# A change to a kernel

A Trainium2 kernel in raw Bass. Each change is traced through the code before it is run; then its result is given, and at the end why.

## The inputs

From the reference program:

~~~python
D_MODEL = 1024
BATCH = 1
SEQ = 512
DEPTH = 2
CTX_LEN = 256
GRID_W = 64
BLOCK = 128
WINDOW = 128
ROPE_BASE = 10000.0
EPS = 1e-6
N_MOD = 6
D_FF = 4 * D_MODEL
A_HEADS = 4
A_HEAD_DIM = D_MODEL // 8
A_WIDTH = A_HEADS * A_HEAD_DIM
A_GATES = 4 * A_HEADS
B_HEADS = 8
B_KV_HEADS = 2
B_HEAD_DIM = D_MODEL // 16
B_WIDTH = B_HEADS * B_HEAD_DIM
B_KV_WIDTH = B_KV_HEADS * B_HEAD_DIM
AB_IN = 4 * A_WIDTH + A_GATES + B_WIDTH + 2 * B_KV_WIDTH
AB_OUT = A_WIDTH + B_WIDTH
C_HEADS = 8
C_KV_HEADS = 2
C_HEAD_DIM = D_MODEL // 8
C_WIDTH = C_HEADS * C_HEAD_DIM
C_KV_WIDTH = C_KV_HEADS * C_HEAD_DIM
C_IN = C_WIDTH + 2 * C_KV_WIDTH
D_MIX = D_MODEL
HEAD_DIM = 64
A_WIDTH_2 = A_HEADS * HEAD_DIM
A_CHUNK = 128
B_DK = 64
B_DV = 64
B_WIDTH_2 = B_HEADS * B_DV
B_CONV = 4
B_CHUNK = 64
C_HEADS_2 = 4
C_DK = 32
C_DV = 64
C_KEY = C_HEADS_2 * C_DK
C_WIDTH_2 = C_HEADS_2 * C_DV
C_RANK = 16
C_TAU = 16.0
C_CHUNK = 64
D_FF_2 = 2816
ALPHA = (2.0 * DEPTH) ** 0.25
EPS_2 = 1e-5
def setup_inputs(seed=0):
    out = dict(first_inputs(seed))
    for name, value in second_inputs(seed + 1).items():
        if name != "x":
            out[name + "_2"] = value
    return out
def setup_inputs(seed=0):
    import zlib
    import numpy as np
    out = dict(_drawn_inputs(seed))
    spreads = {}
    factors = {'norm1_g': 3.129,
     'mlstm_norm_g': 8.0,
     'swa_q_norm_g': 8.0,
     'swa_k_norm_g': 8.0,
     'swa_sink': 8.0,
     'c_q_norm_g': 8.0,
     'c_k_norm_g': 8.0,
     'sgu_ln_g_2': 8.0,
     'sgu_ln_b_2': 57.543,
     'sgu_b_2': 3.502,
     'gdn_norm_g_2': 2.838,
     'gla_gate_b_2': 8.0,
     'gla_norm_g_2': 5.131}
    for name, (base, spread) in spreads.items():
        noise = np.random.default_rng([zlib.crc32(name.encode()), seed]).standard_normal(out[name].shape)
        drawn = base * np.exp(spread * noise) if base else spread * noise
        out[name] = __import__('jax').numpy.asarray(drawn.astype(out[name].dtype))
    for name, factor in factors.items():
        out[name] = (out[name] * factor).astype(out[name].dtype)
    return out
~~~

## The kernel

This version passes the check below. Parts that the changes do not touch are left out, as marked.

~~~python
from contextlib import ExitStack
import numpy as np
import concourse.bass as bass
from concourse import mybir
F32 = mybir.dt.float32
F32R = mybir.dt.float32r
ALU = mybir.AluOpType
ACT = mybir.ActivationFunctionType
AX = mybir.AxisListType.X
P = 128
D = 1024
KD = D // P
# ... lines 13 to 23 left out
ALL = [(0, 384), (384, 768)]
LAT = [(256, 768)]
# ... lines 26 to 28 left out
VECS = [("c", 8), ("c_ctx", 8), ("ada_b", 96), ("norm1_g", 16), ("norm2_g", 16), ("mlstm_g", 4),
# ... lines 30 to 32 left out
        ("gla_gb", 2), ("gla_g", 2), ("eps1", 1), ("eps2", 1), ("epsl", 1), ("one", 1)]
# ... lines 34 to 45 left out
    at, out = 0, {}
# ... lines 47 to 53 left out
def consts():
# ... lines 55 to 75 left out
    return [np.concatenate([np.asarray(a[n], np.float32) for n, _ in group], 1) for group in (SHARED, FIRST, SECOND)]
# ... lines 77 to 90 left out
def mlp_stream(up, down, ff, parts, first):
    s, n = [], ff // P // parts
    for q in range(parts):
# ... lines 94 to 106 left out
def stream():
# ... lines 108 to 121 left out
    for l in range(2):
        for f in ("f", None, "g"):
            if f is None:
# ... lines 125 to 130 left out
            else:
                s += mlp_stream([f"{f}1_{l}", f"{f}3_{l}"], f"{f}2_{l}", FF2, PARTS[2], 2)
# ... lines 133 to 136 left out
class Signal:
    def __init__(self, sem):
        self.sem = sem
        self.seen = {}
    def at(self, who, k):
        return self.seen.get(who, 0) + k + 1
    def advance(self, who, n):
        self.seen[who] = self.seen.get(who, 0) + n
# ... lines 145 to 147 left out
class Out:
    def __init__(self, bank, ready, who, freed, reuse):
        self.bank, self.ready, self.who, self.freed, self.reuse = bank, ready, who, freed, reuse
class Banks:
# ... lines 152 to 154 left out
    def take(self, who):
        bank = self.first + self.n % (8 - self.first)
        self.n += 1
        self.done[who] += 1
        out = Out(bank, self.n, who, self.done[who], self.user[bank])
        self.user[bank] = (who, self.done[who])
        return out
def program(nc, xT_d, vec_d, shared_d, first_d, second_d, gup_d, sguw_d, sgub_d, crow_d, ada_d, w_d, out_d):
    with ExitStack() as ctx:
        def sb(name, cols):
            return ctx.enter_context(nc.sbuf_tensor(name, [P, cols], F32))
# ... lines 166 to 171 left out
        XH = ctx.enter_context(nc.sbuf_tensor("XH", [P, 2 * KD, TOK], F32))
        X, H = XH[:, 0:KD, :], XH[:, KD:2 * KD, :]
# ... lines 174 to 181 left out
        mods = ctx.enter_context(nc.sbuf_tensor("mods", [P, 2, 2, 48], F32))
        amul = ctx.enter_context(nc.sbuf_tensor("amul", [P, 2, 2, 2, 8], F32))
# ... lines 184 to 186 left out
        def V(name, i=0, n=1):
            return vec[:, VOFF[name][0] + i:VOFF[name][0] + i + n]
# ... lines 189 to 223 left out
        norm_ready = signal("normed_ready")
# ... lines 225 to 228 left out
        first_high = signal("first_slice_high_part_by_act")
# ... lines 230 to 280 left out
        def sq_buf(t, m, lo, hi):
            if t["sums"] == "mean":
# ... lines 283 to 287 left out
        def row_sums_pe(pe, t):
            if t["sums"] == "mean":
# ... lines 290 to 307 left out
            tile_acc.advance("pe", (KD - 2) * n)
            tile_sq.advance("pe", KD * n)
        def roots_table():
            nc.scalar.preload_act_table_set("natural_log_exp_and_others")
        def squares_act(act, t):
# ... lines 313 to 315 left out
            if t["sums"] == "mean":
# ... lines 317 to 324 left out
        def square_sums(dve, t, ms):
# ... lines 326 to 333 left out
            if KD - 2 in ms:
                tile_sq.advance("dve", n * KD)
                tile_acc.advance("dve", n * (KD - 2))
        def sums_ahead_dve(dve, t):
            m = t["m"]
            if t["sums"] == "squares":
# ... lines 340 to 342 left out
            if m == KD - 3:
# ... lines 344 to 346 left out
                nc.vector.tensor_scalar(mean[:], PS[:, 1, :], 2.0 / D, None, ALU.mult).then_inc(first_used.sem, 1)
                dve.wait_ge(first_used.sem, first_used.next("dve"))
                for k in range(m):
                    nc.vector.tensor_tensor(sq_buf(t, k, lo, hi), X[:, k, lo:hi], mean[:], ALU.subtract).then_inc(mean_used.sem, 1)
            if m == KD - 1:
                square_sums(dve, t, [KD - 2])
        def sums_dve(dve, t):
            m = t["m"]
            if t["sums"] == "squares":
# ... lines 356 to 367 left out
            if m >= KD - 3:
                nc.vector.tensor_tensor(sq_buf(t, m, lo, hi), X[:, m, lo:hi], mean[:], ALU.subtract).then_inc(mean_used.sem, 1)
# ... lines 370 to 373 left out
        def first_slice_pe(pe, unit):
            weights = [split_tiles(pe, t["n"]) for t in unit]
            pe.wait_ge(first_high.sem, first_high.next("pe", unit[0]["high_first"]))
            for t, (w_hi, w_lo, _) in zip(unit, weights):
                for o, (lo, hi) in zip(t["outs"], t["segs"]):
                    if o.reuse:
                        pe.wait_ge(evac[o.reuse[0]].sem, o.reuse[1])
                    for w in (w_hi, w_lo):
                        pe.matmul(PS[:, o.bank, 0:hi - lo], w[:, 0, :], t["rhs"](0, lo, hi)[0], start=(w is w_hi), stop=False)
            pe.wait_ge(unit[0]["input_ready"][0].sem, unit[0]["input_ready"][1][0])
            for t, (w_hi, w_lo, last_of_slab) in zip(unit, weights):
                for o, (lo, hi) in zip(t["outs"], t["segs"]):
                    ins = pe.matmul(PS[:, o.bank, 0:hi - lo], w_hi[:, 0, :], t["rhs"](0, lo, hi)[1], start=False, stop=False)
                if last_of_slab:
                    used_up(ins)
        def gemm_pe(pe, tiles):
            at = 0
            while at < len(tiles):
# ... lines 392 to 396 left out
                for k in range(1 if "high_first" in unit[0] else 0, kt):
                    if k in unit[0].get("beside_pe_at", {}):
                        unit[0]["beside_pe_at"][k](pe)
                    if k == 0 and unit[0].get("sums") == "mean" and unit[0]["m"] == KD - 3:
# ... lines 401 to 403 left out
                    for t in unit:
                        w_hi, w_lo, last_of_slab = split_tiles(pe, t["n"])
                        for o, (lo, hi) in zip(t["outs"], t["segs"]):
# ... lines 407 to 409 left out
                            for j, (w, x) in enumerate(((w_hi, x_hi), (w_hi, x_lo), (w_lo, x_hi))):
                                flags = dict(start=(k == 0 and j == 0), stop=(k == kt - 1 and j == 2))
                                if t["mode"] == "F":
                                    ins = pe.matmul(PS[:, o.bank, 0:hi - lo], w[:, 0, :], x, **flags)
                                else:
                                    ins = pe.matmul(PS[:, o.bank, 0:t["n"] * P], x, w.rearrange("p a b -> p (a b)"), **flags)
                            if k == kt - 1:
                                ins.then_inc(mm_done.sem, 1)
                        if last_of_slab:
                            if k == kt - 1:
                                Weights.used.append((mm_done, t["outs"][-1].ready))
                            else:
                                used_up(ins)
                if "beside_pe" in unit[-1]:
                    unit[-1]["beside_pe"](pe)
# ... lines 425 to 433 stand in the diff
            for t in tiles[:n]:
                t["last_slab"] = tiles[n - 1]["last_slab"]
            return tiles
        ada_loaded = [signal(f"ada_half_loaded{i}") for i in range(ADA_SLOTS)]
        ada_used = signal("ada_half_used")
        def ada_slot(n):
            return (rstd, mean, ada_extra)[n % ADA_SLOTS]
        def ada_fetch(pool):
            for n in range(2 * len(ADA_LATER)):
                if n == 0:
                    pool.wait_ge(affine_done.sem, KD * len(ALL))
                if n == 48:
                    pool.wait_ge(affine_done.sem, 2 * KD * len(ALL))
# ... lines 447 to 466 left out
        def ada_close(dve, l, lo, hi):
            dve.wait_ge(ada_used.sem, 2 * ADA_LATER.index((l, hi - 1)) + 2)
            step = ada_col(l, lo + 1, 0) - ada_col(l, lo, 0)
            for s in range(step // 2):
                at, out = ada_col(l, lo, s), mods[:, l, s, lo:hi]
                parts = [small[:, at + f:at + f + step * (hi - lo - 1) + 1:step] for f in range(2)]
                v_link(dve, nc.vector.tensor_tensor(out, parts[0], parts[1], ALU.add))
                v_link(dve, nc.vector.tensor_tensor(out, out, V("ada_b", 48 * l + lo, hi - lo), ALU.add))
# ... lines 475 to 478 left out
        def gain(l, s, n):
            g = V("norm1_g" if n == 0 else "norm2_g", 8 * l, 8)
            return nc.vector.scalar_tensor_tensor(out=amul[:, l, s, n, :], in0=mods[:, l, s, 24 * n + 8:24 * n + 16],
# ... lines 482 to 486 left out
        def gemm_evac(eng, who, tiles):
            for i, t in enumerate(tiles + [dict(late=None), dict(late=None)]):
# ... lines 489 to 496 left out
                if who == "act" and "sums" in t:
                    squares_act(eng, t)
                if who == "dve":
# ... lines 500 to 506 left out
                    if "sums" in t:
                        sums_ahead_dve(eng, t)
                for o, (lo, hi) in zip(t["outs"], t["segs"]):
                    if o.who == who:
                        eng.wait_ge(mm_done.sem, o.ready)
                        width = hi - lo if t["mode"] == "F" else t["n"] * P
                        t["ev"](eng, PS[:, o.bank, 0:width], lo, hi).then_inc(evac[who].sem, 1)
                    if who == "dve" and t["post"]:
                        t["post"](eng, o, lo, hi)
                if who == "dve" and "sums" in t:
# ... lines 517 to 523 left out
        def ftile(rhs, segs, who, ev, kt=KD, post=None, late=None):
            return dict(mode="F", n=1, kt=kt, segs=segs, rhs=rhs, ev=ev, post=post, late=late, outs=[banks.take(who) for _ in segs],
                        last_slab=planned(kt))
        def ttile(rhs, toks, n, who, ev):
            return dict(mode="T", n=n, kt=KD, segs=[(P * t, P * t + P) for t in toks], rhs=rhs, ev=ev, post=None, late=None,
                        outs=[banks.take(who) for _ in toks], last_slab=planned(KD, n))
# ... lines 530 to 535 left out
        def xhi(second, k, lo, hi):
            return XHI2[:, k, lo - CTX:hi - CTX] if second else XHI[:, k, lo:hi]
# ... lines 538 to 541 left out
        def split_tiles_of(segs, first=0):
# ... lines 543 to 546 left out
        def split_input(dve, src, second, k, lo, hi):
            x, x_hi = src[:, k, lo:hi], xhi(second, k, lo, hi)
            high_part(x_hi, x).then_inc(xhi_ready.sem, 1)
            dve.wait_ge(xhi_ready.sem, xhi_ready.next("dve"))
            low_part(dve, src, second, k, lo, hi)
        def low_part(dve, src, second, k, lo, hi):
            nc.vector.tensor_tensor(H_r[:, k, lo:hi], src[:, k, lo:hi], xhi(second, k, lo, hi).bitcast(F32), ALU.subtract).then_inc(xlo_ready.sem, 1)
# ... lines 554 to 556 left out
        def split_dve(src, second, segs, first=0):
            def fn(dve):
                for k in range(first, KD):
                    for lo, hi in segs:
                        split_input(dve, src, second, k, lo, hi)
                    split_ahead(dve, k, 3)
            return fn
        def copy_act(dst, scale=1.0):
            def ev(eng, ps, lo, hi):
                return nc.scalar.activation(dst(lo, hi), ps, ACT.Copy, scale=scale)
# ... lines 567 to 573 left out
        def norm_beside(group, mat, scale, gain, rotate, turn, done=None):
            def pe_fn(pe):
                for j, (src, sq, o) in enumerate(group):
# ... lines 577 to 580 left out
                    bn_sum.advance("pe", 1)
            def act_fn(act):
                nc.scalar.preload_act_table_set("natural_log")
                for j, (src, sq, o) in enumerate(group):
                    act.wait_ge(bn_sum.sem, bn_sum.next("act"))
                    ins = nc.scalar.activation(sq, PS[:, j, 0:src.shape[-1]], ACT.Ln, bias=V("eps1"), scale=scale)
                roots_table()
                a_link(act, ins)
                for src, sq, o in group:
                    nc.scalar.activation(sq, sq, ACT.Exp, scale=-0.5).then_inc(bn_std.sem, 1)
# ... lines 591 to 619 left out
        mean, mean_r = with_rounded("mean", [P, 512])
        ada_extra = sb("ada_extra", 512)
        silu_ctx = sb("silu_ctx", D)
        silu_rows = (con2[:, FIRST_AT["cos128"]:FIRST_AT["cos128"] + D], silu_ctx[:])
        def root(i):
            return mean if i == 1 else rstd
        def norm_act(act, segs, eps, centred, affine, last):
            inverse_roots(act, segs, eps, centred)
            scaled_act(act, segs, affine, None if last else centred)
        def scaled_act(act, segs, affine, second=None):
            for k in range(KD):
                if k in (1, 4):
# ... lines 632 to 638 stand in the diff
            def log(i):
                lo, hi = segs[i]
                if centred:
                    return nc.scalar.activation(rstd[:], rstd[:], ACT.Ln, bias=V(eps))
                return nc.scalar.activation(root(i)[:, 0:hi - lo], PS[:, i, 0:hi - lo], ACT.Ln, bias=V(eps), scale=1.0 / D)
            def power(i):
                r = root(i)[:, 0:segs[i][1] - segs[i][0]]
                nc.scalar.activation(r, r, ACT.Exp, scale=-0.5).then_inc(std_ready.sem, 1)
            if centred:
                sum_ready.advance("act", 2)
# ... lines 649 to 673 left out
            for k in range(1, KD):
                for i, (lo, hi) in enumerate(segs):
                    dve.wait_ge(sq_ready.sem, sq_ready.at("dve", k * n + i))
                    if k >= 2:
                        dve.wait_ge(first_acc.sem, first_acc.at("dve", (k - 2) * n + i))
                    nc.vector.tensor_tensor(tmp_sq[:, 0, lo:hi], tmp_sq[:, 0, lo:hi], tmp_sq[:, k, lo:hi], ALU.add).then_inc(first_acc.sem, 1)
        def first_norm_dve(dve, segs):
            split_up_to(dve, RAW_SLABS + 1)
            for k in range(KD):
                for lo, hi in segs:
# ... lines 684 to 690 stand in the diff
            if centred:
                dve.wait_ge(sum_ready.sem, sum_ready.next("dve"))
                v_link(dve, nc.vector.scalar_tensor_tensor(out=scratch[:], in0=PS[:, 1, :], scalar=1.0 / D, in1=ada_extra[:],
                                                           op0=ALU.mult, op1=ALU.subtract))
                v_link(dve, nc.vector.tensor_tensor(scratch[:], scratch[:], scratch[:], ALU.mult))
                dve.wait_ge(sum_ready.sem, sum_ready.next("dve"))
                nc.vector.scalar_tensor_tensor(out=rstd[:], in0=PS[:, 0, :], scalar=1.0 / D, in1=scratch[:],
                                               op0=ALU.mult, op1=ALU.subtract).then_inc(var_ready.sem, 1)
                v_link(dve, nc.vector.scalar_tensor_tensor(out=mean[:], in0=PS[:, 1, :], scalar=1.0 / D, in1=ada_extra[:],
                                                           op0=ALU.mult, op1=ALU.add))
                for k in range(3):
                    ins = centre(k)
                v_link(dve, ins)
            else:
                sum_ready.advance("dve", len(segs))
            dve.wait_ge(std_ready.sem, std_ready.next("dve", len(segs)))
            def split(k, lo, hi):
                if last:
                    return
                dve.wait_ge(affine_done.sem, affine_done.next("dve"))
                if k == 0:
                    dve.wait_ge(first_high.sem, first_high.next("dve"))
                    low_part(dve, X if centred else H, centred, k, lo, hi)
                else:
                    split_input(dve, X if centred else H, centred, k, lo, hi)
                if hi == TOK:
                    split_ahead(dve, k, 3)
            parts = [(k, i) for k in range(KD) for i in range(len(segs))]
            lag = 1 if centred else 2
            for n, (k, i) in enumerate(parts):
                lo, hi = segs[i]
                if centred and k >= 3:
# ... lines 723 to 732 stand in the diff
                for s, a, b in streams(lo, hi):
                    ins = nc.scalar.activation(into(a, b) if into else H[:, k, a:b], H[:, k, a:b], ACT.Identity,
                                               bias=mods[:, l, s, 24 * n + k:24 * n + k + 1], scale=amul[:, l, s, n, k:k + 1])
                return ins
            return affine
        def layer_norm_affine(name, l):
            def affine(act, k, lo, hi, into=None):
                return nc.scalar.activation(into(lo, hi) if into else X[:, k, lo:hi], H[:, k, lo:hi], ACT.Identity, bias=V(name + "_b", 8 * l + k),
                                            scale=V(name + "_g", 8 * l + k))
            return affine
# ... lines 743 to 745 left out
        def ada_act(act):
# ... lines 747 to 749 left out
            nc.scalar.activation(cs[:, :, 0], V("c", 0, 8), ACT.Silu)
            nc.scalar.activation(cs[:, :, 1], V("c_ctx", 0, 8), ACT.Silu).then_inc(silu_c.sem, 1)
            act.wait_ge(loaded.sem, 32)
            first_squares_act(act, ALL)
            inverse_roots(act, ALL, "eps1", False)
# ... lines 755 to 769 left out
        def ada_pe(pe):
            pe.wait_ge(silu_c.sem, 1)
            for i in range(N_ADA):
                if i == N_ADA - 1:
                    pe.wait_ge(loaded.sem, 32)
                    first_sums_pe(pe, ALL)
# ... lines 776 to 784 left out
            pe.wait_ge(ada_row.sem, N_ADA)
            for m in range(ADA_FIRST):
                ins = pe.transpose(PS[:, 6, 2 * m:2 * m + 2], ada_rows[0:2, P * m:P * m + P], C("ident")[0:2, 0:2])
            ins.then_inc(ada_done.sem, 1)
        def ada_dve(dve):
            dve.wait_ge(vec_loaded.sem, 16)
            dve.wait_ge(loaded.sem, 32)
            sum_ready.advance("dve", len(ALL))
            first_squares_dve(dve, ALL)
            dve.wait_ge(std_ready.sem, std_ready.next("dve", len(ALL)))
# ... lines 795 to 800 stand in the diff
                                                    PS[:, 6, 0:2 * ADA_FIRST].rearrange("p (m s) -> p m s", s=2)[:, :, s],
                                                    V("ada_b", 0, ADA_FIRST), ALU.add))
                gain(0, s, 0)
        at_s, at_nb, at_p = signal("scores_ready"), signal("minus_max_ready"), signal("exp_ready")
        at_n, at_t, at_tc = signal("probs_normed"), signal("probs_turned"), signal("turned_probs_copied")
        at_o, at_oc = signal("head_outputs_ready"), signal("head_outputs_copied")
        at_q, at_k = signal("query_halves_ready"), signal("key_halves_ready")
        def halve(dve, x, x_hi, x_lo, done):
            v_link(dve, nc.vector.tensor_copy(x_hi, x))
            nc.vector.tensor_tensor(x_lo, x, x_hi.bitcast(F32), ALU.subtract).then_inc(done.sem, 1)
        def attention(groups, scale, p_at, pt_at, by_diagonal, beside={}, halving={}):
# ... lines 812 to 828 left out
            def pe_fn(pe):
                for i in range(n + 3):
# ... lines 831 to 848 left out
                    if i >= 6:
# ... lines 850 to 856 left out
                        last = gi == len(groups) - 1
                        for t in range(0 if last else len(kts) * quarter // 4, len(kts) if last else len(kts) * (quarter + 1) // 4):
                            ins = pe.matmul(out_of(gi), g["v"](kts[t]), turned[gi % 2][:, t, :],
                                            start=(t == 0), stop=(t == len(kts) - 1))
                        if last or quarter == 3:
# ... lines 862 to 878 left out
                for s_, c_ in ((at_p, n), (at_n, n), (at_tc, n), (at_oc, len(groups))):
                    s_.advance("pe", c_)
            def dve_fn(dve):
                if -1 in halving:
                    halving[-1](dve)
                for i in range(n + 1):
                    if i < n:
# ... lines 886 to 893 left out
                        if g["sinks"]:
                            v_link(dve, nc.vector.tensor_scalar(col(i, 1), col(i, 0), scale, g["sinks"][j], ALU.mult, ALU.max))
                            ins = nc.vector.tensor_scalar(col(i, 2), col(i, 1), -1.0, None, ALU.mult)
                        else:
                            ins = nc.vector.tensor_scalar(col(i, 2), col(i, 0), -scale, None, ALU.mult)
# ... lines 899 to 917 left out
                at_s.advance("dve", n)
                at_p.advance("dve", n)
                at_t.advance("dve", n)
            def act_fn(act):
                for i in range(n + 4):
                    if i < n:
# ... lines 924 to 927 left out
                        if g["sinks"]:
                            nc.scalar.activation(col(i, 4), g["sinks"][j], ACT.Exp, bias=col(i, 2))
                        nc.scalar.activation(probs[i % 3][:, 0:nk(g)], s_all(i, g), ACT.Exp, bias=col(i, 2), scale=scale,
# ... lines 931 to 948 left out
                at_nb.advance("act", n)
                at_t.advance("act", n)
                at_o.advance("act", len(groups))
# ... lines 952 to 973 left out
        def ab_plan():
            banks.first = 2
            t = [ftile(x_h, ALL, "dve", rows_dve_to([(gi, 0, 64), (gf, 64, 64)], 0))]
            t.append(ftile(x_h, ALL, "act", copy_square(to(kb), to(sqkb))))
            t += [ftile(x_h, ALL, "act", copy_square(to(qb[:, m, :]), to(sqb[:, m, :]))) for m in range(4)]
            t += [ftile(x_h, ALL, "act", copy_act(to(qa[:, m, :]))) for m in range(4)]
            t += [ftile(x_h, ALL, "act", copy_act(to(ka[:, m, :]), P ** -0.5)) for m in range(4)]
            t += [ftile(x_h, ALL, "act", func_act(to(oa[:, m, :]), ACT.Sigmoid)) for m in range(4)]
# ... lines 982 to 986 left out
            def group(tile, x, sq, gain):
                return norm_beside([(x[:, a:b], sq[:, a:b], o) for (a, b), o in zip(ALL, tile["outs"])], "blk64", 1.0 / 64, gain,
                                   rotate_b, [(x[:, CTX:TOK], turn_b)])
            groups = [group(t[1], kb, sqkb, V("swa_k"))] + [group(t[2 + m], qb[:, m, :], sqb[:, m, :], V("swa_q")) for m in range(4)]
# ... lines 991 to 1001 left out
        def residual(l, gate, m):
            def ev(eng, ps, lo, hi):
                for s, a, b in streams(lo, hi):
                    ins = nc.vector.scalar_tensor_tensor(out=X[:, m, a:b], in0=ps[:, a - lo:b - lo],
                                                         scalar=mods[:, l, s, gate + m:gate + m + 1],
# ... lines 1007 to 1027 left out
        def with_sums(tiles, kind):
            for m, t in enumerate(tiles):
                t["sums"], t["m"] = kind, m
# ... lines 1031 to 1068 left out
        def gates_act(act, outs):
            act.wait_ge(evac["dve"].sem, outs[-1].freed)
            a_link(act, nc.scalar.activation(F_, F_, ACT.Identity, bias=V("gb_f")[0:64]))
            nc.scalar.activation(g_, g_, ACT.Identity, bias=V("gb_i")[0:64])
            a_link(act, nc.scalar.activation(T1, F_, ACT.Abs))
            a_link(act, nc.scalar.activation(T1, T1, ACT.Exp, scale=-1.0))
            nc.scalar.activation(T1, T1, ACT.Ln, bias=V("one")[0:64]).then_inc(gate_act.sem, 1)
        def gates_copy_act(act):
# ... lines 1077 to 1079 left out
            nc.scalar.activation(emt, PS[:, 1, 0:384].rearrange("p (t d h) -> p t d h", t=6, d=2)[:, :, :, 0:4], ACT.Exp,
                                 scale=-1.0).then_inc(gate_copied.sem, 1)
# ... lines 1082 to 1113 left out
        STEPS = [(i, s) for i, (_, (_, hi)) in enumerate(PASSES) for s in range(hi // P)]
        PASS_END = [max(n for n, (j, _) in enumerate(STEPS) if j == i) for i in range(len(PASSES))]
# ... lines 1116 to 1124 left out
        def diag_buf(d, s):
            return H[:, 6 + d, P * s:P * s + P]
        def head_rows(h, lo, hi):
            return qa[:, h, lo:hi].rearrange("p (b u c) -> p b u c", u=2, c=P)
        def mlstm_pe(pe):
# ... lines 1130 to 1147 left out
            for n, (i, s) in enumerate(STEPS):
# ... lines 1149 to 1156 left out
                for d in range(2):
                    a, b, _ = reach(d, s, lo, hi)
                    for u in range(a // P, b // P):
                        first = 0 if d == 0 or lo else u
                        last = lo // P + u if d == 0 else hi // P - 1
                        ins = pe.matmul(PS[:, 4 + 2 * d + u // 2, 256 * (u % 2):256 * (u % 2) + 129], W_[:, n % WSLOTS, d, P * u:P * u + P],
                                        va[:, s, h, :], start=(s == first), stop=(s == last), skip_group_check=True)
                ins.then_inc(ml_p.sem, 1)
        def mlstm_act(act):
            def squares(i):
                h, (lo, hi) = PASSES[i]
                act.wait_ge(ml_h.sem, i + 1)
                for t in range(lo // P, hi // P):
                    nc.scalar.activation(H[:, h, P * t:P * t + P], qa[:, h, P * t:P * t + P], ACT.Square, accum_out=row_sq[:, h, t:t + 1])
            for n, (i, s) in enumerate(STEPS):
# ... lines 1172 to 1176 left out
                for d in range(2):
                    a, b, q = reach(d, s, lo, hi)
                    bias = gt[:, s, d, h:h + 1]
                    if q is not None:
                        ins = nc.scalar.activation(W_[:, n % WSLOTS, d, q:q + P], diag_buf(d, s), ACT.Exp, bias=bias)
                        a, b = (q + P, b) if d == 0 else (a, q)
                    if b > a:
                        ins = nc.scalar.activation(W_[:, n % WSLOTS, d, a:b], PS[:, d, a:b], ACT.Exp, bias=bias, scale=-1.0)
# ... lines 1185 to 1188 left out
        def mlstm_dve(dve):
# ... lines 1190 to 1198 left out
            def divide(i):
# ... lines 1200 to 1202 left out
                sums = PS[:, 4:8, :].rearrange("p (d b) (u c) -> p d b u c", d=2, u=2)
                floor = emt[:, lo // P:hi // P, :, h].rearrange("p (b u) d -> p d b u", u=2)
                r = row_div[:, 0:2 * nt].rearrange("p (d b u) -> p d b u", d=2, u=2)
                other = mean[:, 0:hi - lo].rearrange("p (b u c) -> p b u c", u=2, c=P)
                out = head_rows(h, lo, hi)
                dve.wait_ge(ml_p.sem, PASS_END[i] + 1)
                den = sums[:, :, 0:nb, :, P]
# ... lines 1210 to 1212 left out
                nc.vector.tensor_tensor(out, sums[:, 0, 0:nb, :, 0:P], r[:, 0].unsqueeze(3).to_broadcast([P, nb, 2, P]), ALU.mult)
                nc.vector.tensor_tensor(other, sums[:, 1, 0:nb, :, 0:P], r[:, 1].unsqueeze(3).to_broadcast([P, nb, 2, P]),
# ... lines 1215 to 1218 left out
            for n, (i, s) in enumerate(STEPS):
# ... lines 1220 to 1224 left out
                for d in range(2):
                    a, b, _ = reach(d, s, lo, hi)
# ... lines 1227 to 1241 left out
        def mlstm_out_act(act):
            rs = small[:, 136:160]
            a_link(act, nc.scalar.activation(rs, rs, ACT.Ln, bias=V("eps1"), scale=1.0 / P))
            nc.scalar.activation(rs, rs, ACT.Exp, scale=-0.5).then_inc(mo_std.sem, 1)
            act.wait_ge(dup_ready.sem, 1)
            for n in range(2):
                for j, (a, b) in enumerate(ALL):
                    ins = nc.scalar.activation(kd_hi[:, n, a:b], PS[:, 4 + 2 * n + j, 0:b - a], ACT.Copy)
            ins.then_inc(dup_copied.sem, 1)
        def mlstm_out_pe(pe):
            for n in range(2):
                for j, (a, b) in enumerate(ALL):
# ... lines 1254 to 1262 left out
        def mlstm_out_dve(dve):
            def put(h):
                dve.wait_ge(mo_t.sem, h + 1)
                for j, (a, b) in enumerate(ALL):
                    ins = nc.vector.scalar_tensor_tensor(out=H[:, h, a:b], in0=PS[:, 2 * (h % 2) + j, 0:b - a], scalar=V("mlstm_g", h),
# ... lines 1268 to 1277 left out
        def low_keys(dve, n):
            dve.wait_ge(dup_copied.sem, 1)
            for j, (a, b) in enumerate(ALL):
                ins = nc.vector.tensor_tensor(kd_lo[:, n, a:b], PS[:, 4 + 2 * n + j, 0:b - a], kd_hi[:, n, a:b].bitcast(F32), ALU.subtract)
            ins.then_inc(at_k.sem, 1)
        def b_groups():
            out = []
            for blk in range(NT):
# ... lines 1286 to 1291 left out
                for kv in range(2):
                    heads = [4 * kv + j for j in range(4)]
                    half = [64 * (h % 2) for h in heads]
                    def put(ps, kv=kv, blk=blk):
                        for par in range(2):
                            ins = nc.scalar.activation(H[64 * par:64 * par + 64, 4 + 2 * kv:6 + 2 * kv, blk * P:blk * P + P],
                                                       ps[:, par::2, :], ACT.Copy)
                        return ins
                    out.append(dict(q=[(query_high(blk)[o:o + 64, h // 2, :], qb_lo[o:o + 64, h // 2, blk * P:blk * P + P])
                                       for h, o in zip(heads, half)],
                                    k=[(kd_hi[o:o + 64, kv, :], kd_lo[o:o + 64, kv, :]) for o in half], q_need=blk + 1, k_need=kv + 1, v=lambda kt, kv=kv: vb[:, kt, 64 * kv:64 * kv + 64],
                                    lat=lat, masks=masks, sinks=[V("sink", h) for h in heads], put=put, m=64))
            return out
        FILL_FROM = 4
        def out_ahead(m, tile, first_slab):
            def weights(pe):
                return [split_tiles(pe, 1)[0:2] for _ in range(4)]
            kept = {}
            def step(seg):
                o, (lo, hi) = tile["outs"][seg], tile["segs"][seg]
                def pe_fn(pe):
# ... lines 1313 to 1318 left out
                    for k, (w_hi, w_lo) in enumerate(kept["w"]):
                        x_hi, x_lo = x_h(k, lo, hi)
                        for j, (w, x) in enumerate(((w_hi, x_hi), (w_hi, x_lo), (w_lo, x_hi))):
                            ins = pe.matmul(PS[:, o.bank, 0:hi - lo], w[:, 0, :], x, start=(k == 0 and j == 0), stop=(k == 3 and j == 2))
# ... lines 1323 to 1328 left out
                def dve_fn(dve):
                    dve.wait_ge(mm_done.sem, o.ready)
                    tile["ev"](dve, PS[:, o.bank, 0:hi - lo], lo, hi).then_inc(evac["dve"].sem, 1)
# ... lines 1332 to 1335 left out
        def attn_b():
# ... lines 1337 to 1339 left out
            tiles = [ftile(x_h, ALL, "dve", residual(0, 16, m), kt=4) for m in range(KD)]
            banks.first = 0
            beside = {}
            def split_head(k):
                def dve_fn(dve):
                    for lo, hi in ALL:
                        split_input(dve, H, False, k, lo, hi)
# ... lines 1347 to 1352 left out
            for k in range(4):
                beside[k] = split_head(k)
                Fresh.at += len(ALL)
# ... lines 1356 to 1392 left out
        def c_plan():
            banks.first = 2
            t = [ftile(x_h, ALL, "act", copy_square(to(kc[:, m, :]), to(sqk[:, m, :]))) for m in range(2)]
            t += [ftile(x_h, LAT, "act", copy_square(to_lat(qc[:, m, :]), to_lat(sqq[:, m, :]))) for m in range(8)]
            t.append(ttile(x_h, range(NT), 2, "act", copy_act(lambda lo, hi: vc[:, lo // P, :])))
            banks.first = 0
            def k_group(m):
                return norm_beside([(kc[:, m, a:b], sqk[:, m, a:b], o) for (a, b), o in zip(ALL, t[m]["outs"])], "ones", 1.0 / P, V("c_k"),
                                   rotate_c, [(kc[:, m, CTX:TOK], turn_c[0])])
            def q_group(m):
                return norm_beside([(qc[:, i, :], sqq[:, i, :], t[2 + i]["outs"][0]) for i in (m, m + 1)], "ones", 1.0 / P, V("c_q"),
# ... lines 1404 to 1417 left out
        def c_groups():
            out = []
            for blk in range(NLT):
                for kv in range(2):
                    def put(ps, kv=kv, blk=blk):
                        return nc.scalar.activation(H[:, 4 * kv:4 * kv + 4, CTX + blk * P:CTX + blk * P + P], ps, ACT.Copy)
# ... lines 1424 to 1442 left out
        Y = H[:, :, CTX:TOK]
        def ffn_plans(l):
# ... lines 1445 to 1448 left out
            for q in range(PARTS[2]):
                up = []
                for m in range(n):
                    a = ftile(x_x, LAT, "act", lambda eng, ps, lo, hi, m=m: nc.scalar.activation(h[:, m, :], ps, ACT.Silu))
# ... lines 1453 to 1455 left out
                    up += [a, ftile(x_x, LAT, "dve", times, post=split_hidden(*(
# ... lines 1457 to 1462 left out
                down = [ftile(lambda k, lo, hi: (h_hi[:, k, :], h_lo[:, k, :]), LAT, "dve", add_to(m, q == 0), kt=n)
# ... lines 1464 to 1466 left out
                out += (together(up, 4) if q == 0 else up) + down_tiles(with_sums(down, "mean") if q == PARTS[2] - 1 else down, 1, n)
# ... lines 1468 to 1471 left out
        def conv_dve(l, i):
            t = CONV_ORDER[i]
            y, x = area(SC + 2048 + 512 * (i % 4), 512), qkv[:, t, :]
            tap = [V("conv", 48 * l + 12 * n + t) for n in range(4)]
# ... lines 1476 to 1484 left out
        def conv_first_tap(l, i):
            t = CONV_ORDER[i]
            def ev(act, ps, lo, hi):
# ... lines 1488 to 1490 left out
                return nc.scalar.activation(area(SC + 2048 + 512 * (i % 4), 512), ps, ACT.Copy, scale=V("conv", 48 * l + 36 + t))
# ... lines 1492 to 1511 left out
        def l2_roots_act(act):
            roots_table()
            for i in range(4):
                act.wait_ge(l2_sum.sem, l2_sum.next("act"))
                ins = nc.scalar.activation(sq_l2[i], PS[:, i, :], ACT.Ln, bias=V("epsl"))
            a_link(act, ins)
            for i in range(4):
                nc.scalar.activation(sq_l2[i], sq_l2[i], ACT.Exp, scale=-0.5).then_inc(l2_std.sem, 1)
# ... lines 1520 to 1525 left out
        def in_plan(l):
            banks.first = 4
            t = [ftile(x_x, LAT, "dve", rows_dve_to([(be, 0, 8), (de, 32, 8), (gl, 64, 16)], CTX))]
            t += [ftile(x_x, LAT, "act", conv_first_tap(l, i), post=conv_dve(l, i), late=conv_act(i)) for i, m in enumerate(CONV_ORDER)]
            t += [ftile(x_x, LAT, "act", func_act(to_lat(zp[:, m, :]), ACT.Silu)) for m in range(4)]
            t += [ftile(x_x, LAT, "dve", copy_dve(to_lat(d))) for d in (qg, kg)]
            t += [ftile(x_x, LAT, "act", func_act(to_lat(rg[:, m, :]), ACT.Silu)) for m in range(2)]
            t += [ftile(x_x, LAT, "act", func_act(to_lat(d), ACT.Gelu_apprx_tanh)) for d in (up_[:, 0, :], up_[:, 1, :], vp_[:, 0, :], vp_[:, 1, :])]
# ... lines 1534 to 1563 left out
        row0, row1 = rstd[0:8, :], mean[0:8, :]
# ... lines 1565 to 1569 left out
        def gla_gate_act(act, l):
            roots_table()
            act.wait_ge(ga_low.sem, ga_low.next("act"))
            a_link(act, nc.scalar.activation(gate_arg, PS[:, 0, :], ACT.Identity, bias=V("gla_gb", l)))
            a_link(act, nc.scalar.activation(gate_log, gate_arg, ACT.Abs))
            a_link(act, nc.scalar.activation(gate_log, gate_log, ACT.Exp, scale=-1.0))
            nc.scalar.activation(gate_log, gate_log, ACT.Ln, bias=V("one")).then_inc(ga_log.sem, 1)
# ... lines 1577 to 1581 left out
        def gate_logs_act(act, l, gates):
# ... lines 1583 to 1585 left out
            a_link(act, nc.scalar.activation(r, r, ACT.Identity, bias=V("dt_b", l)[0:8]))
            a_link(act, nc.scalar.activation(row0, r, ACT.Abs))
            nc.scalar.activation(small[0:8, 56:57], V("a_log", l)[0:8], ACT.Exp)
            a_link(act, nc.scalar.activation(row0, row0, ACT.Exp, scale=-1.0))
            nc.scalar.activation(row0, row0, ACT.Ln, bias=V("one")[0:8]).then_inc(gr_exp.sem, 1)
# ... lines 1591 to 1612 left out
        def zero_rows_dve(dve, l):
# ... lines 1614 to 1616 left out
            for _, t_r, at in row_splits:
# ... lines 1618 to 1628 left out
        def spread(pe, dst, name, at, rows, base=0):
# ... lines 1630 to 1668 left out
        def mix_plan():
# ... lines 1670 to 1675 left out
            tiles = with_sums([ftile(lambda k, lo, hi: x_x(MIX_ORDER[k], lo, hi), LAT, "dve", ev_for(m)) for m in range(KD)], "mean")
# ... lines 1677 to 1689 left out
        _, e1, e2, kdec = (area(4096 + 512 * i, 512) for i in range(4))
# ... lines 1691 to 1753 left out
        def units_act(act, l):
# ... lines 1755 to 1759 left out
            a_link(act, nc.scalar.activation(rstd[:], PS[:, 1, :], ACT.Ln, bias=V("eps2"), scale=1.0 / 256))
            nc.scalar.activation(rstd[:], rstd[:], ACT.Exp, scale=-0.5).then_inc(sg_std.sem, 1)
# ... lines 1762 to 1764 left out
            nc.scalar.activation(e2, bc, ACT.Exp, scale=-1.0)
# ... lines 1766 to 1771 left out
        def centre_v_dve(dve):
            dve.wait_ge(sg_z.sem, sg_z.next("dve"))
            v_link(dve, nc.vector.tensor_scalar(mean[:], PS[:, 0, :], 1.0 / 256, None, ALU.mult))
            for t in range(2):
                ins = nc.vector.tensor_tensor(vp_[:, t, :], vp_[:, t, :], mean[:], ALU.subtract)
# ... lines 1777 to 1780 left out
        def norm_v_dve(dve, l):
            dve.wait_ge(sg_mean.sem, sg_mean.next("dve"))
            dve.wait_ge(sg_std.sem, sg_std.next("dve"))
            for t in range(2):
                v_link(dve, nc.vector.tensor_tensor(vp_[:, t, :], vp_[:, t, :], rstd[:], ALU.mult))
                ins = nc.vector.tensor_scalar(vp_[:, t, :], vp_[:, t, :], V("sgu_g", 2 * l + t), V("sgu_b", 2 * l + t), ALU.mult, ALU.add)
# ... lines 1787 to 1833 left out
        def pt_of(h):
            return pair(area(22016 + 512 * h, 512)) if h < 4 else pair(H[:, h - 2, CTX:TOK])
# ... lines 1836 to 1855 left out
        def form_pe(pe):
# ... lines 1857 to 1866 left out
            def products(p, bank, of):
                for n in range(4):
                    for s in range(2):
                        ins = pe.matmul(PS[:, bank + 4 * s, P * n:P * n + P], qkv[half(s), 4 + p, P * n:P * n + P],
# ... lines 1871 to 1886 left out
            so_kb.advance("pe", 4)
            so_arg.advance("pe", 8)
            so_lt.advance("pe", 8)
            so_L.advance("pe", 8)
# ... lines 1891 to 1948 left out
        def solve_act(act):
# ... lines 1950 to 1959 left out
            for g in range(2):
                act.wait_ge(so_off.sem, so_off.next("act"))
                nc.scalar.activation(X64[quad(1), 16 * g:16 * g + 16, 0:32], PS[quad(1), 4 + g, :].rearrange("p (m c) -> p m c", m=16),
                                     ACT.Copy, scale=-1.0).then_inc(so_offa.sem, 1)
# ... lines 1964 to 1969 left out
            so_top.advance("act", 4)
# ... lines 1971 to 1999 left out
        def rows_dve_of_inverse(dve, first, last):
            for j in range(first, last):
# ... lines 2002 to 2041 left out
        S = area(11264, 4, P)
# ... lines 2043 to 2100 left out
        def rec_dve(dve):
# ... lines 2102 to 2134 left out
            (lo, hi), = LAT
            for k in MIX_ORDER[:2]:
                split_input(dve, H, True, k, lo, hi)
# ... lines 2138 to 2145 left out
        def mix_last_sums_pe(pe):
# ... lines 2147 to 2150 left out
            mx_std.advance("pe", 6)
        def mix_act(act):
# ... lines 2153 to 2158 left out
            for group in (range(4), range(4, 6)):
                for i in group:
                    act.wait_ge(mx_sum.sem, mx_sum.next("act"))
                    ins = nc.scalar.activation(sq_mix[i], PS[:, i % 4, :], ACT.Ln, bias=V("eps2"), scale=1.0 / 64)
                a_link(act, ins)
                for i in group:
                    nc.scalar.activation(sq_mix[i], sq_mix[i], ACT.Exp, scale=-0.5).then_inc(mx_std.sem, 1)
            high_up_to(act, Splits.high + 1)
        def mix_dve(dve, l):
            (lo, hi), = LAT
# ... lines 2169 to 2177 left out
            for i, k in enumerate(MIX_ORDER[2:]):
                y, gain = Y[:, k, :], V("gla_g" if k >= 6 else "gdn_g", l)
                dve.wait_ge(mx_std.sem, mx_std.next("dve"))
                v_link(dve, nc.vector.scalar_tensor_tensor(out=y, in0=y, scalar=gain, in1=sq_mix[i], op0=ALU.mult, op1=ALU.mult))
                split_input(dve, H, True, k, lo, hi)
# ... lines 2183 to 2198 left out
        def add(pe=None, act=None, dve=None, barrier=True):
            stages.append((pe, act, dve, barrier))
        def add_gemm(tiles, before=None):
            tiles[0]["input_ready"] = (xlo_ready, Fresh.need)
            first = [o.bank for t in tiles[:tiles[0].get("together", 1)] for o in t["outs"]]
            if Fresh.ended and len(first) < 6:
                Fresh.ended["unread"] = max(b for b in range(2, 8) if b not in first)
            Fresh.ended = tiles[-1] if "sums" in tiles[-1] else None
            if Fresh.high_first:
                tiles[0]["high_first"] = Fresh.high_first
            Fresh.high_first = 0
            def act_fn(e):
                if before:
                    before(e)
                gemm_evac(e, "act", tiles)
# ... lines 2214 to 2223 stand in the diff
        def add_split(src, second, segs, first=0):
            add(None, lambda e: (high_up_to(e, Splits.high + 1), high_up_to(e, Splits.high + 1)), split_dve(src, second, segs, first), barrier=False)
            split_tiles_of(segs, first)
        add(ada_pe, lambda e: (ada_act(e), later_loads(e)), ada_dve)
        add(None, lambda e: scaled_act(e, ALL, modulate(0, 0)), lambda e: first_norm_dve(e, ALL), barrier=False)
        split_tiles_of(ALL)
        Norms.affine += KD * len(ALL)
        add_gemm(ab_plan(), before=silu_rows_act)
        add(mlstm_pe, lambda e: (gates_copy_act(e), mlstm_act(e)), mlstm_dve)
        add(mlstm_out_pe, mlstm_out_act, mlstm_out_dve)
        add(*attn_b())
        add_split(H, False, ALL, 4)
        add_gemm(out_plan(0, ALL))
        add_norm(ALL, "eps1", False, modulate(0, 1))
        add_gemm(mlp_plans(0, ALL))
        add_norm(ALL, "eps1", False, modulate(1, 0))
        add_gemm(c_plan(), before=rope_act)
# ... lines 2241 to 2252 stand in the diff
            add(rec_pe, rec_act, rec_dve, barrier=False)
# ... lines 2254 to 2262 stand in the diff
            for pe_part, _, _, barrier in stages:
                if pe_part:
                    pe_part(pe)
                if barrier:
                    end_stage(pe, "pe")
        @block.scalar
        def _(act):
            for _, act_part, _, barrier in stages:
                if act_part:
# ... lines 2272 to 2275 left out
        def _(dve):
            for _, _, dve_part, barrier in stages:
# ... lines 2278 to 2282 left out
        def _(pool):
            ada_fetch(pool)
        @block.sync
        def _(sp):
# ... lines 2287 to 2294 left out
            for k in range(KD):
                sp.wait_ge(affine_done.sem, Norms.affine - KD + k + 1)
                sp.dma_start(out_d[P * k:P * k + P, :], X[:, k, CTX:TOK]).then_inc(stored.sem, 16)
            sp.wait_ge(stage.sem, 3 * sum(barrier for _, _, _, barrier in stages))
            sp.wait_ge(stored.sem, 16 * KD)
def kernel(**inputs):
# ... lines 2301 to 2311 left out
    packed = dict(
# ... lines 2313 to 2321 left out
        eps1=np.full((P, 1), EPS1), eps2=np.full((P, 1), EPS2), epsl=np.full((P, 1), EPSL), one=np.ones((P, 1)))
    vec = np.concatenate([np.asarray(packed[n], np.float32) for n, _ in VECS], 1)
# ... lines 2324 to 2326 left out
        for c, n, at in pieces:
# ... lines 2328 to 2342 left out
    shared, first, second = consts()
    arrays = dict(
        xT=np.concatenate([a["ctx"][0], a["x"][0]], 0).T, vec=vec, shared=shared, first=first, second=second,
# ... lines 2346 to 2357 left out
~~~

## The check

Each version is built for the chip and then run in the instruction-level simulator with its race detector on. The run must end, and the outputs must be finite and agree with the reference within bounds. A version can fail by a data race, a semaphore race, a deadlock, NaN or inf, wrong values, a read of memory that it has not written, or a refusal by the build. The simulator fills memory that was never written with NaN and refuses most reads of bytes that still belong to an earlier tile. The race detector takes semaphore waits and drains, with what follows from them, as order. Queue order serves between TensorE's matmuls and transposes, except in the row-tile case below; on another engine it does not order a compute instruction's write after an earlier compute instruction's read, whatever the distance. It also counts as data races, when nothing orders them, two engines on one PSUM bank and 32-partition quadrant, reads included; two matmuls from different row tiles of one tiling mode into one bank and quadrant; and two Pool instructions in which different Q7 cores both read or both write the same 16 partitions, the cores being counted from each operand's start partition. A wait on an engine's compute instruction covers its earlier compute instructions. Most reads of SBUF or PSUM bytes last written under another tensor's name are refused, padding included.

## Change 1, to the kernel above

~~~diff
--- before.py
+++ after.py
@@ -425,9 +425,9 @@
             if "sums" in tiles[-1]:
                 row_sums_pe(pe, tiles[-1])
                 if "unread" in tiles[-1]:
-                    keep_busy_pe(pe, tiles[-1]["unread"])
-        def keep_busy_pe(pe, bank):
-            for _ in range(6):
+                    keep_busy_pe(pe, tiles[-1]["unread"], 5 if tiles[-1]["sums"] == "mean" else 3)
+        def keep_busy_pe(pe, bank, n):
+            for _ in range(n):
                 pe.matmul(PS[:, bank, :], C("ones"), con[:, 0:512], start=True, stop=True)
         def together(tiles, n):
             tiles[0]["together"] = n
@@ -632,7 +632,7 @@
                     high_up_to(act, Splits.high + 1)
                 for lo, hi in segs:
                     act.wait_ge(norm_ready.sem, norm_ready.next("act"))
-                    if k == 0 and second is not None:
+                    if k == 0 and second is not None and len(segs) > 1:
                         affine(act, k, lo, hi, into=lambda a, b: xhi(second, k, a, b)).then_inc(first_high.sem, 1)
                     affine(act, k, lo, hi).then_inc(affine_done.sem, 1)
         def inverse_roots(act, segs, eps, centred):
@@ -684,7 +684,11 @@
                     dve.wait_ge(affine_done.sem, affine_done.next("dve"))
                     split_input(dve, H, False, k, lo, hi)
                 split_ahead(dve, k, 2)
-        def norm_dve(dve, segs, centred, last):
+        def modulation_factors(l, n):
+            return lambda k: (amul[:, l, 0, n, k:k + 1], mods[:, l, 0, 24 * n + k:24 * n + k + 1])
+        def layer_norm_factors(name, l):
+            return lambda k: (V(name + "_g", 8 * l + k), V(name + "_b", 8 * l + k))
+        def norm_dve(dve, segs, centred, factors, last):
             def centre(k):
                 (lo, hi), = segs
                 return nc.vector.tensor_tensor(H[:, k, lo:hi], X[:, k, lo:hi], mean[:], ALU.subtract)
@@ -723,10 +727,15 @@
                     v_link(dve, centre(k))
                 nc.vector.tensor_tensor(H[:, k, lo:hi], (H if centred else X)[:, k, lo:hi], root(i)[:, 0:hi - lo],
                                         ALU.mult).then_inc(norm_ready.sem, 1)
+                if n == 0 and len(segs) == 1 and not last:
+                    dve.wait_ge(norm_ready.sem, norm_ready.at("dve", 0))
+                    scale, bias = factors(k)
+                    nc.vector.tensor_scalar(xhi(centred, k, lo, hi), H[:, k, lo:hi], scale, bias, ALU.mult, ALU.add).then_inc(first_high.sem, 1)
                 if n >= lag:
                     split(parts[n - lag][0], *segs[parts[n - lag][1]])
             for k, i in parts[-lag:]:
                 split(k, *segs[i])
+            norm_ready.advance("dve", len(parts))
         tmp_sq = area(0, KD, TOK)
         def modulate(l, n):
             def affine(act, k, lo, hi, into=None):
@@ -795,6 +804,7 @@
             for k in range(KD):
                 for i, (lo, hi) in enumerate(ALL):
                     nc.vector.tensor_tensor(H[:, k, lo:hi], X[:, k, lo:hi], root(i)[:, 0:hi - lo], ALU.mult).then_inc(norm_ready.sem, 1)
+            norm_ready.advance("dve", KD * len(ALL))
             dve.wait_ge(ada_done.sem, 1)
             for s in range(2):
                 v_link(dve, nc.vector.tensor_tensor(mods[:, 0, s, 0:ADA_FIRST],
@@ -2214,10 +2224,10 @@
             add(lambda e: gemm_pe(e, tiles), act_fn, lambda e: gemm_evac(e, "dve", tiles), barrier="sums" not in tiles[-1])
         class Norms:
             affine = 0
-        def add_norm(segs, eps, centred, affine, last=False):
+        def add_norm(segs, eps, centred, affine, factors=None, last=False):
             Norms.affine += KD * len(segs)
             def dve_fn(e):
-                norm_dve(e, segs, centred, last)
+                norm_dve(e, segs, centred, factors, last)
             add(None, lambda e: norm_act(e, segs, eps, centred, affine, last), dve_fn, barrier=last)
             split_tiles_of(segs)
             Fresh.high_first = len(segs)
@@ -2241,12 +2251,12 @@
         add(*attn_c)
         add_split(H, False, LAT)
         add_gemm(out_plan(1, LAT))
-        add_norm(LAT, "eps1", False, modulate(1, 1))
+        add_norm(LAT, "eps1", False, modulate(1, 1), modulation_factors(1, 1))
         add_gemm(mlp_plans(1, LAT))
         add_split(X, True, LAT)
         for l in range(2):
             add_gemm(ffn_plans(l), before=second_loads(l))
-            add_norm(LAT, "eps2", True, layer_norm_affine("ln1", l))
+            add_norm(LAT, "eps2", True, layer_norm_affine("ln1", l), layer_norm_factors("ln1", l))
             add_gemm(in_plan(l), before=third_loads(l))
             add(form_pe, form_act, form_dve)
             add(lambda e, l=l: (units_pe(e, l), solve_pe(e)), lambda e, l=l: (compact(e, 3), units_act(e, l), solve_act(e)), lambda e, l=l: solve_dve(e, l))
@@ -2254,9 +2264,9 @@
             add(mix_first_sums_pe, mix_act, lambda e, l=l: mix_dve(e, l), barrier=False)
             split_tiles_of(LAT)
             add_gemm(mix_plan())
-            add_norm(LAT, "eps2", True, layer_norm_affine("ln2", l))
+            add_norm(LAT, "eps2", True, layer_norm_affine("ln2", l), layer_norm_factors("ln2", l))
             add_gemm(ffn_plans(l))
-            add_norm(LAT, "eps2", True, layer_norm_affine("ln3", l), last=(l == 1))
+            add_norm(LAT, "eps2", True, layer_norm_affine("ln3", l), layer_norm_factors("ln3", l), last=(l == 1))
         block = ctx.enter_context(nc.Block())
         @block.tensor
         def _(pe):
~~~

### Trace

1. Hunks in the diff's order.
   - `keep_busy_pe` takes a count: 5 for "mean" tiles, otherwise 3, instead of 6. It writes PS bank `unread`.
   - `scaled_act`: the extra ACT `affine` into `xhi` with `first_high` now needs `len(segs) > 1`.
   - New `modulation_factors` and `layer_norm_factors` return [P, 1] slices. `norm_dve` gains `factors`.
   - `norm_dve`: after the first multiply, for one segment and not `last`, a DVE `tensor_scalar` reads H[:, 0, lo:hi], writes `xhi(centred, 0, lo, hi)` and increments `first_high`. `norm_ready` is advanced for "dve" at the end.
   - `ada_dve` advances `norm_ready` for "dve" by KD * len(ALL) = 16.
   - `add_norm` passes `factors`. The LAT calls supply them; the two ALL calls do not.

2. Dummy matmuls. They use `start=True, stop=True` in bank `unread`, with `C("ones")` and `con` as before. Only the trip count changes, from 6 to 3 or 5. No increment is attached in the printed lines, so no wait value depends on the count. Closed.

3. `norm_ready` on DVE. `at("dve", 0)` gives seen + 1. `ada_dve` makes 8 * 2 = 16 increments and then advances 16. Each ALL norm makes 16 and advances 16, so after two of them seen is 48. The LAT norm after `out_plan(1, LAT)` then waits for 49. Its first multiply raises the count from 48 to 49, so the wait is met. It advances 8 afterwards, so the next single-segment norm waits for 57. Could the wait be met by another increment? All printed increments are DVE's, in one stream. Closed, with no deadlock here.

4. `first_high` counts. Each ALL norm has ACT make two increments, PE take `high_first` = 2, and DVE take `next("dve")` at k == 0 for each of two segments. In a LAT norm DVE makes one increment, PE takes 1 and DVE takes 1 in `split`. Totals stay in step: 4 after the two ALL norms, 5 after the first LAT norm. Is there a semaphore race now that two engines increment it? DVE has itself waited for ACT's increments through `next("dve")` before its first one, and no ALL norm follows the LAT ones. For `last`, neither side increments. Closed.

5. The factors themselves. `modulate` scales by `amul[:, l, s, n, k:k + 1]` with bias `mods[:, l, s, 24 * n + k:...]`. The new pair is the same with s = 0. `cs[:, :, 0]` holds the SiLU of `V("c")` and `cs[:, :, 1]` that of `c_ctx`; s = 0 is the latent stream, which is what LAT covers. With l = 1, n = 1, k = 0 the bias column is 24 in both. The layer norm pair uses `_g` as scale and `_b` as bias, as `layer_norm_affine` does. Values agree.

6. Are `amul` and `mods` ready for a DVE read? DVE writes them through `tensor_tensor` and `gain`. The `norm_ready` wait before the new instruction covers DVE's earlier instructions, those included. Legality: one SBUF tensor input, two fp32 [P, 1] scalars of the same dtype, SBUF output. The Trainium skill's VectorE page asks that two such scalars share a dtype, and they do. `norm_v_dve` uses the same form with two `V` scalars. Closed.

7. The write of `xhi(.., 0, lo, hi)` on DVE. PE's latest readers of that slab belong to the preceding gemm, whose last tiles DVE evacuated after waiting on `mm_done`. MATMULs finish in program order by the skill's TensorE page. PE's new reader waits on `first_high`. Closed. DVE's `low_part` reads it after `first_high.next("dve")`. Closed.

8. The new read of H[:, 0, lo:hi]. Who else touches these bytes? ACT runs `scaled_act`:
   `act.wait_ge(norm_ready.sem, norm_ready.next("act"))`, then, with one segment, directly
   `affine(act, k, lo, hi).then_inc(affine_done.sem, 1)`.
   Take the centred norms first. `layer_norm_affine` reads H[:, 0] and writes X[:, 0, lo:hi]; DVE reads only H[:, 0] for `xhi`. Two reads of H do not conflict, and `centre(0)` has read X[:, 0] before the multiply that ACT waits for. The centred case holds.

9. Now the uncentred single-segment norm, `add_norm(LAT, "eps1", False, modulate(1, 1), modulation_factors(1, 1))`, with n = 0, k = 0, lo = 256, hi = 768. In `modulate`, with `into` absent, the output is `H[:, k, a:b]` and the input is the same `H[:, k, a:b]`: it works in place. Sequence:
   - DVE multiply writes H[:, 0, 256:768] and brings `norm_ready` to 49.
   - DVE waits for 49, then `tensor_scalar` reads H[:, 0, 256:768] and increments `first_high`.
   - ACT waits for 49 too, then reads and overwrites H[:, 0, 256:768], and increments `affine_done`.

   Both instructions are released by the same increment. Does anything make ACT's write follow DVE's read? ACT's printed path at k = 0 has no wait on `first_high`, since `high_up_to` runs only at k in (1, 4) and its place comes after k = 0 anyway. Does DVE's read precede by another chain? The multiply's completion is the only thing ACT waits on, and the read comes after it. In the other direction, DVE waits on `affine_done` only in `split`, later. So nothing orders the pair.

10. Could the old version have been exposed alike? There the two `affine` calls for k = 0 were both on ACT, one into `xhi` and then the in-place one. The reader has now moved to another engine, whose instruction stream is independent; the Trainium skill's overview states that engines synchronize only through semaphores. The consequence on the chip would be `xhi` formed from a partly modulated H, with `low_part` then subtracting that same `xhi`. The split would still sum to H, but the high part could be of the twice-modulated value. The detector, however, needs only the unordered access.

11. The remaining place: `last` norms skip the new block, and `norm_ready.advance` at the end has no further printed reader. Nothing more arises.

12. Weighing: counts, factors and legality hold, and the centred norms hold. The uncentred LAT norm has a DVE read and an ACT write of H[:, 0, 256:768] released by the same `norm_ready` value, on every schedule. The forecast is a data race reported in that norm.

Verdict before the run: it fails with a data race (chance of passing: 4 in 100).

### Result

The version failed with a data race.

~~~text
RaceCondition: Single-core race (core 0)
WRITE(XH) without proper synchronization with prior op READ(XH) which is DVE instruction #1699, but this WRITE is only synchronized with DVE instructions through #1698.
Prior Instruction I-26288 : DVE TensorScalarPtr wait:S[normed_ready]>=49 out=[dt.float32r@arena_r_51_set+18720:[[24608, 128], [1, 512]]] in=[dt.float32@XH_set+6400:[[12288, 128], [1, 512]], dt.float32@amul_set+40:[[64, 128], [1, 1]], dt.float32@mods_set+120:[[192, 128], [1, 1]]] op0=AluOpType.mult reverse0=False op1=AluOpType.add reverse1=False apply_transpose=False is_tensor_scalar_addr=False is_scalar_tensor_tensor=False is_tensor_tensor_scan=False negate_second_output=False  update:S[first_slice_high_part_by_act]++1
Current Instruction I-21127 : ACT Activation wait:S[normed_ready]>=49 out=[dt.float32@XH_set+6400:[[12288, 128], [1, 512]]] in=[dt.float32@XH_set+6400:[[12288, 128], [1, 512]], dt.float32@mods_set+120:[[192, 128], [1, 1]], dt.float32@amul_set+40:[[64, 128], [1, 1]], 0] func=ActivationFunctionType.Identity  update:S[norm_scaled]++1
~~~

## Trying a fix

Step 9 found it: `normed_ready`>=49 releases both DVE #1699, which reads H[:, 0, 256:768] of `XH`, and ACT I-21127, which overwrites it. A repair that keeps this read on DVE can order the uncentred in-place `affine` after it; `first_high`, incremented by the reader, supplies this, with ACT's count kept.

~~~diff
--- before.py
+++ after.py
@@ -635,4 +635,9 @@
                     if k == 0 and second is not None and len(segs) > 1:
                         affine(act, k, lo, hi, into=lambda a, b: xhi(second, k, a, b)).then_inc(first_high.sem, 1)
+                        first_high.advance("act", 1)
+                    elif k == 0 and second is not None:
+                        high_formed = first_high.next("act")
+                        if not second:
+                            act.wait_ge(first_high.sem, high_formed)
                     affine(act, k, lo, hi).then_inc(affine_done.sem, 1)
         def inverse_roots(act, segs, eps, centred):
~~~

ACT counts its own four increments in the two ALL norms, so the LAT norm waits for 5, which only the DVE read supplies. DVE issues that read before any wait on `affine_done`, so no cycle forms. Centred norms count without waiting, since ACT only reads H there. The remaining risk is a fault hidden behind the first, such as the new DVE write of `xhi` against an older reader in left-out code. Chance of passing: 87 in 100.

The patched version passed the check.

The run confirms that ACT's wait for 5 orders its overwrite after DVE's read and that the counts meet without deadlock; the patched version was not run on a chip. It cures the fault and keeps the high part on DVE. Given up is only the overlap of ACT's k = 0 affine with that read, in the one uncentred LAT norm. ACT's count in the centred norms feeds no later wait, so the pass does not prove it.

## Why change 1 failed

The deciding rule is the one that the check prints: between engines it takes semaphore waits and drains, with what follows from them, as order, and a reader and an overwriter released by the same increment have none between them.

Before the change both k = 0 affines stood in ACT's one stream, the read ahead of the overwrite, as they still do in the ALL norms that pass. By the check's printed rule queue order on ACT does not order such a write after the read, and the printed lines do not show why that pair was not reported. A chip could form `xhi` from already modulated bytes (not run).

The trace in hindsight. The forecast was right, and step 9 decided it. Step 3's 48, 49 and 57 recount correctly, and the message bears out the 49.

One phrase is false if it means the new advance in general. Step 11 says `norm_ready.advance` "has no further printed reader", but `norm_ready.at("dve", 0)` in the next norm uses it, as step 3's 57 does. It holds only for the last two norms, since the final norm skips the new block.

Step 7 rests partly on left-out lines (`out_plan`, `ev_for`). In step 10, "would still sum to H" leaves out the rounding of the low part on its write to `H_r`, whose definition is not printed.

Step 8's centred case is supported: the patched version keeps that DVE read, with no ACT wait on it, and passes.

To carry over. When a read moves from one engine to another, check whether any later instruction, on the old engine or another, overwrites those bytes without being ordered after the moved read, and do so for each variant of the caller: here the same move was sound where the affine wrote X and a race where it wrote H.
